# A change to a kernel

A Trainium2 kernel in raw Bass. Each change is traced through the code before it is run; then its result is given, and at the end why.

## The inputs

From the reference program:

~~~python
D_MODEL = 2048
BATCH = 1
SEQ = 1024
DEPTH = 1
DEC_BATCH = 8
DEC_SEQ = 8
PAST_LEN = 1024
PAGE_SIZE = 128
HEAD_DIM = 128
DIL_PAIRS = ((128, 1), (512, 4), (2048, 16))
N_GROUPS_A = len(DIL_PAIRS)
HEADS_PER_GROUP_A = 4
N_QH_A = N_GROUPS_A * HEADS_PER_GROUP_A
N_KVH_A = HEADS_PER_GROUP_A
WIDTH_A = HEADS_PER_GROUP_A * HEAD_DIM
WINDOW_MAX = 2048
N_QH_B = 8
N_KVH_B = 2
WIDTH_B = N_QH_B * HEAD_DIM
N_IDX_HEADS = 4
IDX_DIM = 64
TOPK_MAX = 256
BLOCK = 128
ROPE_THETA = 10000.0
EPS = 1e-6
SPLIT_SIZES = (N_QH_A * HEAD_DIM, N_KVH_A * HEAD_DIM, N_KVH_A * HEAD_DIM, WIDTH_A,
               N_QH_B * HEAD_DIM, N_KVH_B * HEAD_DIM, N_KVH_B * HEAD_DIM, WIDTH_B,
               N_IDX_HEADS * IDX_DIM, IDX_DIM, N_IDX_HEADS, D_MODEL, D_MODEL)
D_IN = sum(SPLIT_SIZES)
kernel_name = 'hybrid_dilated_dsa_gated_decode_step'
_drawn_inputs = setup_inputs
def setup_inputs(seed: int = 0) -> dict:
    key = jax.random.key(seed)
    ks = jax.random.split(key, 20)
    n_pages = PAST_LEN // PAGE_SIZE
    n_pool = (5 * DEC_BATCH * n_pages + 3) // 4
    win_buf = min(WINDOW_MAX, PAST_LEN)
    def nrm(k, shape, s=1.0):
        return s * jax.random.normal(k, shape, jnp.float32)
    page_table = jax.random.permutation(ks[7], n_pool)[: DEC_BATCH * n_pages].reshape(DEC_BATCH, n_pages).astype(jnp.int32)
    return {
        'x_prompt': nrm(ks[0], (BATCH, SEQ, D_MODEL)),
        'x_sample': nrm(ks[1], (DEC_BATCH, DEC_SEQ, D_MODEL)),
        'cache_win_k': nrm(ks[2], (DEPTH, DEC_BATCH, win_buf, N_KVH_A, HEAD_DIM)),
        'cache_win_v': nrm(ks[3], (DEPTH, DEC_BATCH, win_buf, N_KVH_A, HEAD_DIM)),
        'cache_k': nrm(ks[4], (DEPTH, n_pool, PAGE_SIZE, N_KVH_B, HEAD_DIM)),
        'cache_v': nrm(ks[5], (DEPTH, n_pool, PAGE_SIZE, N_KVH_B, HEAD_DIM)),
        'cache_idx_k': nrm(ks[6], (DEPTH, n_pool, PAGE_SIZE, IDX_DIM)),
        'page_table': page_table,
        'c_prompt': nrm(ks[8], (BATCH, D_MODEL)),
        'c_sample': nrm(ks[9], (DEC_BATCH, D_MODEL)),
        'g_norm': 1.0 + nrm(ks[10], (DEPTH, D_MODEL), 0.02),
        'w_ada': nrm(ks[11], (DEPTH, D_MODEL, 3 * D_MODEL), D_MODEL ** -0.5),
        'b_ada': nrm(ks[12], (DEPTH, 3 * D_MODEL), 0.02),
        'w_in': nrm(ks[13], (DEPTH, D_MODEL, D_IN), D_MODEL ** -0.5),
        'w_pa': nrm(ks[14], (DEPTH, WIDTH_A, D_MODEL), WIDTH_A ** -0.5),
        'w_pb': nrm(ks[15], (DEPTH, WIDTH_B, D_MODEL), WIDTH_B ** -0.5),
        'w_out': nrm(ks[16], (DEPTH, D_MODEL, D_MODEL), D_MODEL ** -0.5),
        'g_final': 1.0 + nrm(ks[17], (D_MODEL,), 0.02),
    }
def setup_inputs(seed=0):
    import zlib
    import numpy as np
    out = dict(_drawn_inputs(seed))
    spreads = {}
    factors = {'g_norm': 3.166, 'g_final': 2.826}
    for name, (base, spread) in spreads.items():
        noise = np.random.default_rng([zlib.crc32(name.encode()), seed]).standard_normal(out[name].shape)
        drawn = base * np.exp(spread * noise) if base else spread * noise
        out[name] = __import__('jax').numpy.asarray(drawn.astype(out[name].dtype))
    for name, factor in factors.items():
        out[name] = (out[name] * factor).astype(out[name].dtype)
    return out
~~~

## The kernel

This version passes the check below. Parts that the changes do not touch are left out, as marked.

~~~python
from contextlib import ExitStack
import numpy as np
import concourse.bass as bass
from concourse import mybir
F32 = mybir.dt.float32
F32R = mybir.dt.float32r
BF16 = mybir.dt.bfloat16
I32 = mybir.dt.int32
ALU = mybir.AluOpType
ACT = mybir.ActivationFunctionType
AX = mybir.AxisListType.X
P = 128
D = 2048
KT = D // P
SEQ = 1024
NB, NT = 8, 8
SMP = NB * NT
TOK = SEQ + SMP
QT = SEQ // P
TT = QT + 1
# ... lines 21 to 41 left out
T_G = N_IDX + N_MAIN
# ... lines 43 to 50 left out
        half = dim // 2
# ... lines 52 to 66 left out
    rows = np.arange(P)
# ... lines 68 to 97 left out
def need(eng, sem, value):
    if not (isinstance(value, int) and value <= 0):
        eng.wait_ge(sem, value)
def decode_step(nc, ins, outs, scr):
    ctx = ExitStack()
    with ctx:
        base = (nc.sbuf_base + 63) // 64 * 64
        def at(name, shape, dt, off):
            return nc.alloc_sbuf_tensor_at(name, shape, dt, offset=base + off)
        def sem(name):
            return ctx.enter_context(nc.semaphore(name))
        banks = ctx.enter_context(nc.psum_tensor("banks", [P, 8, 512], F32))
        ident = at("ident", [P, P], F32, 0)
        identb = at("identb", [P, P], BF16, 512)
        mod_t = at("mod_t", [P, 48, 9], F32, 768)
# ... lines 113 to 115 left out
        ssum = at("ssum", [P, 16], F32, 3328)
        rstd = at("rstd", [P, 16], F32, 3392)
        epst = at("epst", [P, 1], F32, 3456)
# ... lines 119 to 214 left out
        x_tiles = [(ins["x_prompt"][0, t * P:(t + 1) * P, :], P) for t in range(QT)]
# ... lines 216 to 218 left out
        def load_tile(sp, t, src, width=P):
# ... lines 220 to 223 left out
        def split_hi(act, t, par, width=P):
# ... lines 225 to 231 left out
        def split_lo(dve, t, par, width=P):
# ... lines 233 to 236 left out
        def products(pe, t, par, width=P):
# ... lines 238 to 247 left out
        IDX_BANKS = ((0, 1, 2), (4, 5, 6), (3, 0, 1))
# ... lines 249 to 304 left out
        def leave_act(act, t, par, earlier, func, b0=0):
# ... lines 306 to 310 left out
        def leave_rotated(dve, t, par, earlier, rotated, half, rows=P, plain=0, between=None):
# ... lines 312 to 340 left out
        IDX_SRC = [(w_in[:, COL_QI:COL_QI + P], P), (w_in[:, COL_QI + P:COL_QI + 2 * P], P),
# ... lines 342 to 349 left out
        ROWS_OF = lambda t: SMP if t == QT else P
        WIDTH_OF = lambda t: TOK if t == QT else (t + 1) * P
        pick_bank = lambda n: 3 * (n % 2) if PICKS[n // IH] == QT else 2 * (n % 4)
        X_ROWS = lambda s: SMP if s == 0 else P
        X_COLS = lambda s: slice(SEQ, TOK) if s == 0 else slice((s - 1) * P, s * P)
        X_BANK = (4, 5, 6, 2)
        HIDDEN = 4 * TT
        A0 = H_HI
# ... lines 358 to 471 left out
        K_PART = lambda x: slice(x * 2 * P, (x + 1) * 2 * P)
        SPLIT = 2
        K_HI_STEPS = {13: 1, 16: 2, 19: 3, 22: 0}
        K_LO_STEPS = {13: 1, 16: 2, 19: 3, 24: 0}
# ... lines 476 to 682 left out
            def turn(t, kind):
                rows, bank = ROWS_OF(t), turned_bank(t, kind)
                if kind == 3:
                    nc.tensor.transpose(banks[0:rows, bank, 0:ID], kiT[:, t * P:t * P + rows], ident[0:ID, 0:ID])\
                        .then_inc(kv_turned, 1)
                    return
                for src, h0, n, c0 in (((k_t, 0, HA, 0),), ((v_t, 0, HA, 0),), ((k_t, HA, KVB, 0), (v_t, HA, KVB, 256)))[kind]:
                    for h in range(n):
                        nc.tensor.transpose(banks[0:rows, bank, c0 + h * P:c0 + (h + 1) * P],
                                            src[:, h0 + h, t * P:t * P + rows], ident[:])
# ... lines 693 to 843 left out
        TA = NKA // P
# ... lines 845 to 876 left out
        MXB, NMB, LA, LB, RA, RB = 1, 7, 8, 9, 10, 11
# ... lines 878 to 891 left out
        os_out = sem("os_out")
# ... lines 893 to 910 left out
        KEY_BANK = (6, 7, 4, 5, 6, 7, 6, 7, 0, 1)
# ... lines 912 to 921 left out
        def load_rows(sp, b, par, win, pool, landed, win_free=0, pages_free=0):
# ... lines 923 to 1090 left out
        def pe_sample(pe):
            def turn_keys(s, par, groups):
                for j in groups:
# ... lines 1094 to 1101 left out
                    for q in range(4):
# ... lines 1103 to 1108 left out
                        tr = nc.tensor.transpose(banks[:, KEY_BANK[j], q * P:(q + 1) * P], src, ident[:])
# ... lines 1110 to 1120 left out
            def body(b, par, half, last):
# ... lines 1122 to 1125 left out
                for a, z, bank in ((0, 512, 0), (512, NKA, 1), (NKA, NKA + SMP, 1)):
                    c0 = a - 512 * bank
# ... lines 1128 to 1133 left out
                for a, z, bank in ((0, 512, 0), (512, NKA, 1), (NKA, NKA + SMP, 1)):
                    c0 = a - 512 * bank
                    mask = mask_sb[:, a:z] if a < NKA else maskn[:, par, :]
                    mm = nc.tensor.matmul(banks[:, bank, c0:c0 + z - a], identb[:], mask, start=False, stop=True,
# ... lines 1138 to 1145 left out
                for a, z, bank in strips():
                    if bank and not last:
                        pe.wait_ge(kp_dve, b * KC + (KC + bank))
# ... lines 1149 to 1154 left out
                for a, z, bank in strips():
                    mm = nc.tensor.matmul(banks[0:SMP, 3 + bank, 0:z - a], rep_own[:, par, :], keep_sb[:, a:z],
                                          start=False, stop=True, skip_group_check=True)
                mm.then_inc(sb_done, 1)
# ... lines 1159 to 1162 left out
                for c in range(TA + 1):
                    n = min(P, NKA + SMP - c * P)
                    tr = nc.tensor.matmul(banks[0:n, 6, c * 32:(c + 1) * 32], pa_s[:, c * P:c * P + n], same[:, 0:32],
                                          start=True, stop=True)
                tr.then_inc(pa_turned, 1)
                pe.wait_ge(eb_done, b + 1)
                if not first:
                    pe.wait_ge(os_out, b)
# ... lines 1171 to 1179 left out
                else:
                    pe.wait_ge(v_next_landed[par], (half + par) * RAW)
# ... lines 1182 to 1184 left out
                for c in range(TA + 1):
                    for h in range(HA):
                        v = win_v[par][:, c, h * HD:(h + 1) * HD] if c < TA else v_tok[0:SMP, QT, h * HD:(h + 1) * HD]
                        mm = nc.tensor.matmul(banks[32 * h:32 * h + 32, 1, 0:HD], pa_t[0:P if c < TA else SMP, c, :],
                                              v, start=(c == 0), stop=(c == TA), skip_group_check=True)
                mm.then_inc(pva_done, 1)
                pe.wait_ge(pb_out, b + 1)
                for c in range(PAGES + 1):
                    for kv in range(KVB):
                        c0 = (HA + kv) * HD
                        v = pool_v[par][:, c, kv * HD:(kv + 1) * HD] if c < PAGES else v_tok[0:SMP, QT, c0:c0 + HD]
                        w = pb_t[0:P if c < PAGES else SMP, c, kv * 32:(kv + 1) * 32]
                        mm = nc.tensor.matmul(banks[32 * kv:32 * kv + 32, 3, 0:HD], w, v, start=(c == 0),
                                              stop=(c == PAGES), skip_group_check=True)
                mm.then_inc(so_done, 1)
# ... lines 1200 to 1203 left out
        COLS = ((0, 3 * P), (3 * P, 6 * P), (6 * P, TOK))
        WN = [b - a for a, b in COLS]
        NP = [min(b, SEQ) - a for a, b in COLS]
        TILES = ((0, 1, 2), (3, 4, 5), (6, 7, 8))
        NCH = len(COLS)
        CW = 3 * P
        o_hi = at("o_hi", [P, KO, CW], F32R, A0)
# ... lines 1211 to 1225 stand in the diff
        oz_landed = sem("oz_landed")
        og_set = sem("og_set")
        o_hi_set = sem("o_hi_set")
        o_lo_set = sem("o_lo_set")
# ... lines 1230 to 1246 stand in the diff
        y_norm = sem("y_norm")
# ... lines 1248 to 1256 stand in the diff
        def quads(eng, body, alone):
            i = 0
            while i < 4:
                j = i + 1
                if i not in alone:
                    while j < 4 and j not in alone:
                        j += 1
                if j == i + 1:
                    for u in range(4):
                        body(4 * i + u, u, i)
                else:
                    with eng.Fori(i, j) as r:
# ... lines 1269 to 1274 stand in the diff
            nc.vector.tensor_tensor(o_lo[:, ks, 0:n], o_raw[:, ks, 0:n], o_hi[:, ks, 0:n], ALU.subtract)\
                .then_inc(o_lo_set, 1)
        def higher_o(act, ch, g):
            act.wait_ge(og_set, 3 * ch + g + 1)
            ks, n = slice(4 * g, 4 * g + 4), WN[ch]
            nc.scalar.copy(o_hi[:, ks, 0:n], o_raw[:, ks, 0:n]).then_inc(o_hi_set, 1)
        def load_oz(sp, ch):
            (a, b), np_ = COLS[ch], NP[ch]
            if ch:
                sp.wait_ge(prod_done, 2 * KT * (ch - 1) + KT)
            sp.dma_start(o_raw[:, :, 0:np_], scr["att"][:, :, a:a + np_].rearrange("m p n -> p m n"))\
                .then_inc(oz_landed, 16)
            for k0, first, n in ((0, T_ZA, KA), (KA, T_ZB, KB_)):
                sp.dma_start(z_raw[:, k0:k0 + n, 0:b - a], scr["proj"][first:first + n, :, a:b]
                             .rearrange("m p n -> p m n")).then_inc(oz_landed, 16)
        def sp_merge(sp):
            sp.wait_ge(so_done, NB - 1)
            sp.wait_ge(prep_set, 6 * NB)
            for ch, (a, b) in enumerate(COLS):
                n = b - a
                def load_merge(c, u, q):
                    cols, s, mi = bass.ds(c * P, P), c + 2 * KT * ch, c + KT * ch
                    need(sp, u_lo_set, s - 3)
# ... lines 1298 to 1344 stand in the diff
                np_ = NP[ch]
                if np_ < WN[ch]:
                    pool.wait_ge(os_out, NB)
                    nc.gpsimd.tensor_tensor(o_raw[:, :, np_:WN[ch]], o_s[:], z_raw[:, :, np_:WN[ch]], ALU.mult)
                for g in range(3):
                    for k in range(4 * g, 4 * g + 4):
                        each = nc.gpsimd.tensor_tensor(o_raw[:, k, 0:np_], o_raw[:, k, 0:np_], z_raw[:, k, 0:np_], ALU.mult)
                    each.then_inc(og_set, 1)
            gated_o(0)
            for ch in range(NCH):
                if ch + 1 < NCH:
                    gated_o(ch + 1)
                    for j, t in enumerate(TILES[ch]):
                        pool.wait_ge(y_norm, t + 1)
                        pool.dma_start(y_tiles[t][0], y_row[0:ROWS_OF(t), j, :]).then_inc(y_stored, 16)
            pool.wait_ge(y_stored, 16 * 3 * (NCH - 1))
            pool.wait_ge(kv_stored, 16 * 10)
        def act_merge(act):
            def split(s, u, q, ks):
                act.wait_ge(u_landed[u], q * 32 + 32)
                need(act, prod_done, s - 1)
                if isinstance(s, int) and s == 1:
                    act.wait_ge(la_sum, NB)
                nc.scalar.copy(u_hi[u % 2][:, 0:ks, :], u_raw[:, u, 0:ks, :]).then_inc(u_hi_set, 1)
# ... lines 1369 to 1384 stand in the diff
                                     scale=1.0 / D).then_inc(y_root, 1)
            for ch in range(NCH):
                def merge_step(c, u, q):
                    split(c + 2 * KT * ch, u, q + 8 * ch, KO)
                    if isinstance(c, int) and ch + c == 0:
                        for g in (1, 2):
# ... lines 1391 to 1420 stand in the diff
                nc.vector.tensor_tensor(u_lo[u % 2][:, 0:ks, :], u_raw[:, u, 0:ks, :], u_hi[u % 2][:, 0:ks, :],
# ... lines 1422 to 1430 stand in the diff
                nc.vector.tensor_tensor(m_raw[:, bass.ds(c, 1), 0:n].rearrange("p o n -> p (o n)"), ga, gb, ALU.add)\
# ... lines 1432 to 1466 stand in the diff
                dve.wait_ge(y_rstd, ch + 1)
                dve.wait_ge(small_in, 128)
            def normal(ch, j):
                t = TILES[ch][j]
                rows = ROWS_OF(t)
                for i in range(2):
                    part = y_row[0:rows, j, i * (D // 2):(i + 1) * (D // 2)]
# ... lines 1474 to 1493 stand in the diff
                        for g in (1, 2):
                            lower_o(dve, 0, g)
# ... lines 1496 to 1550 stand in the diff
                    if before:
                        before(k)
                    nc.tensor.matmul(dst, u_hi[par][:, k, :], hi[:, k, 0:n], start=(k == (whole or ks)[0]), stop=False)
                    nc.tensor.matmul(dst, u_hi[par][:, k, :], lo[:, k, 0:n], start=False, stop=False)
# ... lines 1555 to 1575 stand in the diff
                    if isinstance(c, int) and c == 0 and ch == 0:
                        pe.wait_ge(o_row_set, 2 * NB - 1)
# ... lines 1578 to 1607 stand in the diff
            dve.drain()
            nc.vector.match_replace(work[:], best8[:], work[:], TAKEN)
            dve.drain()
        def picked(dve, picks):
            nc.vector.tensor_scalar(work[:], work[:], TAKEN, None, ALU.not_equal).then_inc(mask_picked, 1)
            dve.wait_ge(mask_picked, 2 * picks - 1)
            nc.vector.tensor_scalar(work[:], work[:], -BIG, None, ALU.mult).then_inc(mask_picked, 1)
        def own_queries(act):
            act.wait_ge(idx_zeroed, 1)
            act.wait_ge(rot_set, 6)
            for h in range(IH):
                src = qi_t[ID * (h % 2):ID * (h % 2) + ID, h // 2, SEQ:TOK].rearrange(
                    "p (j b t) -> p j b t", b=2, t=NT)
                for b in range(2):
                    last = nc.scalar.copy(qi_own[ID * b:ID * b + ID, h, :, b * NT:(b + 1) * NT], src[:, :, b, :])
            last.then_inc(own_set, 1)
        def index_scores(dve):
# ... lines 1625 to 1630 left out
            for j, t in enumerate(PICKS):
# ... lines 1632 to 1638 left out
                for h in range(IH):
                    dve.wait_ge(relu_set, n + 1)
                    need(dve, acc_step, n)
                    if h == 0:
                        nc.vector.tensor_scalar(out, relu_s[:, n % 2, 0:width], wi_tok[:, t, h:h + 1], None,
                                                ALU.mult).then_inc(acc_step, 1)
                    else:
                        nc.vector.scalar_tensor_tensor(out=out, in0=relu_s[:, n % 2, 0:width],
                                                       scalar=wi_tok[:, t, h:h + 1], in1=out, op0=ALU.mult,
                                                       op1=ALU.add).then_inc(acc_step, 1)
# ... lines 1649 to 1652 left out
                nc.vector.tensor_tensor(tail, tail, own[:], ALU.add).then_inc(acc_set, 1)
        @block.sync
        def _(sp):
# ... lines 1656 to 1660 left out
            sp.dma_start(x_in[0][0:SMP, :], x_tiles[QT][0]).then_inc(x_landed[0], 16)
            def load_x(s):
# ... lines 1663 to 1665 left out
                sp.dma_start(x_in[s % 3][:], x_tiles[s - 1][0]).then_inc(x_landed[s % 3], 16)
            def load_ada(n):
# ... lines 1668 to 1670 left out
                c0 = n % 2 * D + n // 2 * ADA_C
# ... lines 1672 to 1768 left out
        def _(act):
            act.wait_ge(small_in, 80)
            nc.scalar.activation(c_silu[:], c_rows[:], ACT.Silu).then_inc(c_act, 1)
            def square(s):
                act.wait_ge(x_landed[s % 3], 16 * (s // 3 + 1))
                nc.scalar.activation(x_sq[0:X_ROWS(s), :], x_in[s % 3][0:X_ROWS(s), :], ACT.Square,
                                     accum_out=ssum[0:X_ROWS(s), s % 3:s % 3 + 1]).then_inc(x_ssum, 1)
# ... lines 1776 to 2127 left out
def kernel(**inputs):
# ... lines 2129 to 2136 left out
    for name, a in given.items():
        arrays[f"in_{name}"] = a
        ins[name] = nc.dram_tensor(f"in_{name}", a.shape, _mybir.dt.from_np(a.dtype), kind="ExternalInput").ap()
    for name, shape in _OUTS:
        outs[name] = nc.dram_tensor(f"out_{name}", shape, _mybir.dt.float32, kind="ExternalOutput").ap()
    scr = {name: nc.dram_tensor(f"scratch_{name}", shape, _mybir.dt.float32, kind="Internal").ap()
           for name, shape in _SCRATCH}
# ... lines 2144 to 2146 left out
~~~

## The check

Each version is built for the chip and then run in the instruction-level simulator with its race detector on. The run must end, and the outputs must be finite and agree with the reference within bounds. A version can fail by a data race, a semaphore race, a deadlock, NaN or inf, wrong values, a read of memory that it has not written, or a refusal by the build. The simulator fills memory that was never written with NaN and refuses most reads of bytes that still belong to an earlier tile.

## Change 1, to the kernel above

~~~diff
--- before.py
+++ after.py
@@ -1211,15 +1211,21 @@
         z_raw = at("z_raw", [P, KO, CW], F32, A0)
         o_lo = at("o_lo", [P, KO, CW], F32R, A0 + 18432)
         o_raw = at("o_raw", [P, KO, CW], F32, A0 + 18432)
-        r_col = at("r_col", [P, 2, CW], F32, A0 + 36864)
-        sq_out = at("sq_out", [P, 3, P], F32, A0 + 52224)
-        sq_sum = at("sq_sum", [P, KT, 3], F32, A0 + 47744)
+        GN = 4
+        GW = D // GN
+        KQ = KT // 4
+        gate_p = [at(f"gate_p{i}", [P, GW], F32, A0 + off) for i, off in enumerate((36864, 150016, 152064, 154112))]
+        gate_s = at("gate_s", [P, D], F32, A0)
+        gate_nat = at("gate_nat", [9, D], F32, A0 + 119296)
+        low_s = at("low_s", [SMP, GW], F32, A0 + 205312)
+        sq_out = at("sq_out", [P, GW], BF16, A0 + 38912)
+        sq_sum = at("sq_sum", [P, 3, GN], F32, A0 + 47744)
         g_row = [at(f"g_row{i}", [P, D // 2], F32, off) for i, off in enumerate((A0 + 40448, A0 + 48128))]
         m_hi = at("m_hi", [P, KT, CW], F32R, A0 + 70144)
         m_lo = at("m_lo", [P, KT, CW], F32R, A0 + 94720)
         m_raw = at("m_raw", [P, KT, CW], F32, A0 + 94720)
         y_row = at("y_row", [P, 3, D], F32, A0 + 119296)
-        gates = at("gates", [P, 4, 2, CW], F32, A0 + 143872)
+        gates = at("gates", [P, 2, 2, CW], F32, A0 + 143872)
         u_raw = at("u_raw", [P, 4, KT, P], F32, A0 + 156160)
         u_hi = [at(f"u_hi{i}", [P, KT, P], F32R, off) for i, off in enumerate((A0 + 197120, A0 + 188928))]
         u_lo = [at(f"u_lo{i}", [P, KT, P], F32R, off) for i, off in enumerate((A0 + 53760, A0 + 61952))]
@@ -1230,17 +1236,20 @@
         u_landed = [sem(f"u_landed{i}") for i in range(4)]
         u_hi_set = sem("u_hi_set")
         u_lo_set = sem("u_lo_set")
-        gate_landed = [sem(f"gate_landed{i}") for i in range(4)]
+        gate_landed = [sem(f"gate_landed{i}") for i in range(2)]
+        gate_turned = sem("gate_turned")
+        gate_copied = sem("gate_copied")
+        gate_moved = sem("gate_moved")
         prod_done = sem("prod_done")
         u_out = sem("u_out")
         m_set = sem("m_set")
         m_hi_set = sem("m_hi_set")
         m_lo_set = sem("m_lo_set")
-        y_out = sem("y_out")
-        r_turned = sem("r_turned")
+        r_done = sem("r_done")
+        r_gated = sem("r_gated")
         r_added = sem("r_added")
         r_squared = sem("r_squared")
-        x_row_landed = sem("x_row_landed")
+        rows_moved = sem("rows_moved")
         y_ssum = sem("y_ssum")
         y_root = sem("y_root")
         y_rstd = sem("y_rstd")
@@ -1248,9 +1257,10 @@
         y_stored = sem("y_stored")
         y_gained = sem("y_gained")
         y_scaled = sem("y_scaled")
-        y_last = sem("y_last")
-        TURN_AT = 11
-        GAINED = 12 * P
+        GAINED = 3 * GW
+        BY_SCALAR = 2 * GW
+        GROUP_BANKS = ((4, 5, 6), (7, 0, 1), (4, 5, 6), (7, 2, 3))
+        OUT = NCH - 1
         w_pa, w_pb, w_out = ins["w_pa"][0], ins["w_pb"][0], ins["w_out"][0]
         y_tiles = [(outs["y_prompt"][0, t * P:(t + 1) * P, :], P) for t in range(QT)]
         y_tiles.append((outs["y_sample"].rearrange("b t d -> (b t) d"), SMP))
@@ -1269,6 +1279,8 @@
                         for u in range(4):
                             body(4 * r + u, u, r)
                 i = j
+        def wide(tile):
+            return tile.rearrange("p k n -> p (k n)").rearrange("p (k n) -> p k n", n=GW) if len(tile.shape) == 3 else tile
         def lower_o(dve, ch, g):
             dve.wait_ge(o_hi_set, 3 * ch + g + 1)
             ks, n = slice(4 * g, 4 * g + 4), WN[ch]
@@ -1298,47 +1310,53 @@
                     for k0, k1, w in ((0, KA, w_pa), (KA, KO, w_pb)):
                         sp.dma_start(u_raw[:, u, k0:k1, :], w[:, cols].rearrange("(k p) n -> p k n", p=P))\
                             .then_inc(u_landed[u], 16)
-                    need(sp, m_set, mi - 3)
+                    need(sp, m_set, mi - 1)
                     for x in range(2):
-                        sp.dma_start(gates[:, u, x, 0:n], scr["proj"][bass.ds(c + (T_G + x * KT), 1)][0][:, a:b])\
-                            .then_inc(gate_landed[u], 16)
-                def load_out(c, u, q):
-                    cols, s = bass.ds(c * P, P), c + (2 * KT * ch + KT)
-                    sp.wait_ge(u_lo_set, s - 3)
-                    for k0 in (0, KT // 2):
-                        sp.dma_start(u_raw[:, u, k0:k0 + KT // 2, :],
-                                     w_out[k0 * P:(k0 + KT // 2) * P, cols].rearrange("(k p) n -> p k n", p=P))\
-                            .then_inc(u_landed[u], 16)
-                    if isinstance(c, int) and c == 3 and ch + 1 < NCH:
-                        load_oz(sp, ch + 1)
+                        sp.dma_start(gates[:, u % 2, x, 0:n], scr["proj"][bass.ds(c + (T_G + x * KT), 1)][0][:, a:b])\
+                            .then_inc(gate_landed[u % 2], 16)
+                def load_out(s):
+                    g, kq = s // KQ, s % KQ
+                    sp.wait_ge(u_lo_set, 2 * KT * ch + KT + s - 3)
+                    for x in (0, 2):
+                        rows = slice((KQ * kq + x) * P, (KQ * kq + x + 2) * P)
+                        sp.dma_start(wide(u_raw[:, s % 4])[:, x:x + 2, :],
+                                     w_out[rows, g * GW:(g + 1) * GW].rearrange("(k p) n -> p k n", p=P))\
+                            .then_inc(u_landed[s % 4], 16)
                 quads(sp, load_merge, (0,))
                 sp.wait_ge(prod_done, 1)
+                if ch == 0:
+                    sp.wait_ge(gate_copied, 2)
+                    sp.dma_start(scr["resid"][0:9, :], gate_nat[:]).then_inc(gate_moved, 16)
+                    sp.wait_ge(gate_moved, 16)
+                    for g in range(GN):
+                        sp.dma_start(gate_p[g][:], scr["resid"][NB:NB + 1, g * GW:(g + 1) * GW].to_broadcast([P, GW]))\
+                            .then_inc(gate_moved, 16)
                 need(sp, y_stored, 16 * 3 * ch)
                 whole = NP[ch] // P
                 sp.dma_start(y_row[:, 0:whole, :], ins["x_prompt"][0, a:a + NP[ch], :].rearrange("(t p) n -> p t n", p=P))\
-                    .then_inc(x_row_landed, 16)
+                    .then_inc(rows_moved, 16)
                 if whole < 3:
-                    sp.dma_start(y_row[0:SMP, 2, :], x_tiles[QT][0]).then_inc(x_row_landed, 16)
+                    sp.dma_start(y_row[0:SMP, 2, :], x_tiles[QT][0]).then_inc(rows_moved, 16)
                 if ch == 0:
                     for i in range(2):
                         sp.dma_start(g_row[i][:], ins["g_final"][i * (D // 2):(i + 1) * (D // 2)]
                                      .rearrange("(o n) -> o n", o=1).to_broadcast([P, D // 2])).then_inc(small_in, 16)
-                quads(sp, load_out, (0,))
-            done = TT - 3
-            half = GAINED // 2
-            for x in range(2):
-                sp.wait_ge(y_norm, done + x + 1)
-                sp.dma_start(y_tiles[TT - 3][0][:, x * half:(x + 1) * half], y_row[:, 0, x * half:(x + 1) * half])\
-                    .then_inc(y_last, 16)
-            sp.wait_ge(y_scaled, 1)
-            sp.dma_start(y_tiles[TT - 2][0][:, 0:GAINED], y_row[:, 1, 0:GAINED]).then_inc(y_last, 16)
-            for j in range(2):
-                sp.wait_ge(y_norm, done + j + 3)
-                sp.dma_start(y_tiles[TT - 3 + j][0][:, GAINED:D], y_row[:, j, GAINED:D]).then_inc(y_last, 16)
-            sp.wait_ge(y_scaled, 2)
-            sp.wait_ge(y_norm, done + 5)
-            sp.dma_start(y_tiles[TT - 1][0], y_row[0:SMP, 2, :]).then_inc(y_last, 16)
-            sp.wait_ge(y_last, 16 * 6)
+                for unit in range(KT):
+                    load_out(unit)
+                    if unit == 3 and ch + 1 < NCH:
+                        load_oz(sp, ch + 1)
+                    if unit == 3 and ch == OUT:
+                        sp.wait_ge(prod_done, 2 * KT * ch + KT)
+                        for x in range(2):
+                            for b in range(NB):
+                                r0 = x * SMP + b * NT
+                                sp.dma_start(gate_s[r0:r0 + NT, :], scr["resid"][b:b + 1, :].to_broadcast([NT, D]))\
+                                    .then_inc(gate_moved, 16)
+            for j, t in enumerate(TILES[OUT]):
+                sp.wait_ge(y_scaled, j + 1)
+                sp.wait_ge(y_norm, TT - 3 + j + 1)
+                sp.dma_start(y_tiles[t][0], y_row[0:ROWS_OF(t), j, :]).then_inc(rows_moved, 16)
+            sp.wait_ge(rows_moved, 16 * (NCH + 1 + 3))
         def pool_merge(pool):
             def gated_o(ch):
                 pool.wait_ge(oz_landed, 48 * (ch + 1))
@@ -1369,16 +1387,14 @@
             def upper(ch, c):
                 act.wait_ge(m_set, c + (KT * ch + 1))
                 nc.scalar.copy(m_hi[:, bass.ds(c, 1), 0:WN[ch]], m_raw[:, bass.ds(c, 1), 0:WN[ch]]).then_inc(m_hi_set, 1)
-            def squares(ch, c):
-                act.wait_ge(r_added, c + (KT * ch + 1))
-                if isinstance(c, int) and c == 0 and ch:
+            def squares(ch, g, j):
+                rows = ROWS_OF(TILES[ch][j])
+                act.wait_ge(r_added, 3 * GN * ch + 3 * g + j + 1)
+                if ch and g == 0 and j == 0:
                     act.wait_ge(y_ssum, ch)
-                need(act, r_squared, c + KT * ch)
-                for j, t in enumerate(TILES[ch]):
-                    rows = ROWS_OF(t)
-                    last = nc.scalar.activation(sq_out[0:rows, j, :], y_row[0:rows, j, bass.ds(c * P, P)], ACT.Square,
-                                                accum_out=sq_sum[0:rows, bass.ds(c, 1), j])
-                last.then_inc(r_squared, 1)
+                need(act, r_squared, 3 * GN * ch + 3 * g + j)
+                nc.scalar.activation(sq_out[0:rows, :], y_row[0:rows, j, g * GW:(g + 1) * GW], ACT.Square,
+                                     accum_out=sq_sum[0:rows, j, g:g + 1]).then_inc(r_squared, 1)
             def root(ch):
                 act.wait_ge(y_ssum, ch + 1)
                 nc.scalar.activation(rstd[:, 3 * ch:3 * ch + 3], ssum[:, 3 * ch:3 * ch + 3], ACT.Sqrt, bias=epst[:],
@@ -1391,30 +1407,45 @@
                             higher_o(act, 0, g)
                     if not isinstance(c, int) or c >= 2:
                         upper(ch, c - 2)
+                    if isinstance(c, int) and ch == 0 and c in (1, 2):
+                        act.wait_ge(gate_turned, c)
+                        nc.scalar.copy(gate_nat[:, (c - 1) * 2 * GW:c * 2 * GW],
+                                       banks[0:9, 4:6, :].rearrange("p b n -> p (b n)")).then_inc(gate_copied, 1)
                     if isinstance(c, int) and ch:
-                        if c <= 2:
-                            squares(ch - 1, KT - 3 + c)
+                        if c == 1:
+                            squares(ch - 1, GN - 1, 0)
+                            squares(ch - 1, GN - 1, 1)
+                        if c == 2:
+                            squares(ch - 1, GN - 1, 2)
                         if c == 3:
                             root(ch - 1)
-                def out_step(c, u, q):
-                    split(c + (2 * KT * ch + KT), u, q + (8 * ch + 4), KT)
-                    if isinstance(c, int) and c < 2:
+                def out_step(c):
+                    g, kq = c // KQ, c % KQ
+                    split(c + (2 * KT * ch + KT), c % 4, g + (8 * ch + 4), KT)
+                    if c < 2:
                         upper(ch, KT - 2 + c)
-                    if not isinstance(c, int) or c >= 3:
-                        squares(ch, c - 3)
-                    if isinstance(c, int) and 12 <= c < 15 and ch + 1 < NCH:
+                    if g and kq == 1:
+                        squares(ch, g - 1, 0)
+                        squares(ch, g - 1, 1)
+                    if g and kq == 2:
+                        squares(ch, g - 1, 2)
+                    if 12 <= c < 15 and ch + 1 < NCH:
                         higher_o(act, ch + 1, c - 12)
                 quads(act, merge_step, (0,))
-                quads(act, out_step, (0, 3))
-            for c in range(KT - 3, KT):
-                squares(NCH - 1, c)
-            root(NCH - 1)
-            act.wait_ge(y_rstd, NCH)
-            act.wait_ge(y_gained, 6)
-            for j in (1, 2):
-                t = TILES[NCH - 1][j]
-                part = y_row[0:ROWS_OF(t), j, 0:GAINED]
+                for unit in range(KT):
+                    out_step(unit)
+            def scaled(j):
+                t = TILES[OUT][j]
+                act.wait_ge(y_rstd, OUT + j + 1)
+                act.wait_ge(y_gained, 6)
+                part = y_row[0:ROWS_OF(t), j, 0:BY_SCALAR]
                 nc.scalar.activation(part, part, ACT.Copy, scale=rstd[0:ROWS_OF(t), t:t + 1]).then_inc(y_scaled, 1)
+            for j, t in enumerate(TILES[OUT]):
+                squares(OUT, GN - 1, j)
+                act.wait_ge(y_ssum, OUT + j + 1)
+                nc.scalar.activation(rstd[:, t:t + 1], ssum[:, t:t + 1], ACT.Sqrt, bias=epst[:], scale=1.0 / D)\
+                    .then_inc(y_root, 1)
+                scaled(j)
         def dve_merge(dve):
             def split(s, u, ks):
                 dve.wait_ge(u_hi_set, s + 1)
@@ -1422,9 +1453,9 @@
                                         ALU.subtract).then_inc(u_lo_set, 1)
             def merge(ch, c, u, q):
                 n, mi = WN[ch], c + KT * ch
-                dve.wait_ge(gate_landed[u], q * 32 + 32)
+                dve.wait_ge(gate_landed[u % 2], q * 64 + (32 + 32 * (u // 2)))
                 dve.wait_ge(prod_done, c + (2 * KT * ch + 1))
-                ga, gb = gates[:, u, 0, 0:n], gates[:, u, 1, 0:n]
+                ga, gb = gates[:, u % 2, 0, 0:n], gates[:, u % 2, 1, 0:n]
                 nc.vector.tensor_tensor(ga, banks[:, 2 * (u % 2), 0:n], ga, ALU.mult)
                 nc.vector.tensor_tensor(gb, banks[:, 2 * (u % 2) + 1, 0:n], gb, ALU.mult).then_inc(u_out, 1)
                 dve.wait_ge(u_out, mi + 1)
@@ -1432,35 +1463,51 @@
                     .then_inc(m_set, 1)
             def lower(ch, c):
                 dve.wait_ge(m_hi_set, c + (KT * ch + 1))
-                at_c = (slice(None), bass.ds(c, 1), slice(0, WN[ch]))
-                nc.vector.tensor_tensor(m_lo[at_c], m_raw[at_c], m_hi[at_c], ALU.subtract).then_inc(m_lo_set, 1)
-            def gated(ch, c, par):
-                n, np_, oi = WN[ch], NP[ch], c + KT * ch
-                dve.wait_ge(prod_done, c + (2 * KT * ch + KT + 1))
-                need(dve, r_turned, oi - 1)
-                gate = mod_t[:, bass.ds(c + 2 * KT, 1), :].rearrange("p o n -> p (o n)")
-                if np_ < n:
-                    nc.vector.tensor_tensor(r_col[:, par, np_:n].rearrange("p (b t) -> p b t", b=NB),
-                                            banks[:, 4 + par, np_:n].rearrange("p (b t) -> p b t", b=NB),
-                                            gate[:, 0:NB, None].to_broadcast([P, NB, NT]), ALU.mult)
-                nc.vector.tensor_scalar(r_col[:, par, 0:np_], banks[:, 4 + par, 0:np_], gate[:, 8:9], None, ALU.mult)\
-                    .then_inc(y_out, 1)
-            def add_rows(ch, c, par):
-                dve.wait_ge(r_turned, c + (KT * ch + 1))
-                if isinstance(c, int) and c == 0:
-                    dve.wait_ge(x_row_landed, 16 * (ch + 1) + 16 * (ch == NCH - 1))
-                whole = NP[ch] // P
-                dst = y_row[:, 0:whole, bass.ds(c * P, P)]
-                last = nc.vector.tensor_tensor(dst, banks[:, 6 + par, 0:whole * P].rearrange("p (t n) -> p t n", n=P),
-                                               dst, ALU.add)
-                if whole < 3:
-                    dst = y_row[0:SMP, 2, bass.ds(c * P, P)]
-                    last = nc.vector.tensor_tensor(dst, banks[0:SMP, 6 + par, 2 * P:3 * P], dst, ALU.add)
-                last.then_inc(r_added, 1)
+                n = NP[ch]
+                k = bass.ds(c, 1)
+                if n < WN[ch]:
+                    nc.vector.tensor_tensor(m_hi[:, k, n + SMP:n + 2 * SMP], m_raw[:, k, n:n + SMP], m_hi[:, k, n:n + SMP],
+                                            ALU.subtract)
+                nc.vector.tensor_tensor(m_lo[:, k, 0:n], m_raw[:, k, 0:n], m_hi[:, k, 0:n], ALU.subtract)\
+                    .then_inc(m_lo_set, 1)
+            def mults(ch, g, j):
+                return 3 * GN * ch + 3 * g + j + 1 + (g if ch == OUT else 0)
+            def gated(ch, g, j):
+                bank, cols = GROUP_BANKS[g][j], slice(g * GW, (g + 1) * GW)
+                rows = ROWS_OF(TILES[ch][j])
+                if j < 2:
+                    dve.wait_ge(r_done, 2 * GN * ch + 2 * g + j + 1)
+                else:
+                    dve.wait_ge(prod_done, 2 * KT * ch + KT + KQ * (g + 1))
+                if ch + g + j == 0:
+                    dve.wait_ge(gate_moved, 16 * (1 + GN))
+                if g + j == 0:
+                    dve.wait_ge(rows_moved, 16 * (ch + 1) + 16 * (ch == OUT))
+                if rows < P:
+                    if g == 0:
+                        dve.wait_ge(gate_moved, 16 * (1 + GN + 2 * NB))
+                    nc.vector.tensor_tensor(low_s[:], banks[SMP:P, bank, :], gate_s[SMP:P, cols], ALU.mult)
+                    nc.vector.tensor_tensor(banks[0:SMP, bank, :], banks[0:SMP, bank, :], gate_s[0:SMP, cols], ALU.mult)\
+                        .then_inc(r_gated, 1)
+                else:
+                    nc.vector.tensor_tensor(banks[:, bank, :], banks[:, bank, :], gate_p[g][:], ALU.mult)\
+                        .then_inc(r_gated, 1)
+            def add_rows(ch, g, j):
+                bank, rows = GROUP_BANKS[g][j], ROWS_OF(TILES[ch][j])
+                dst = y_row[0:rows, j, g * GW:(g + 1) * GW]
+                dve.wait_ge(r_gated, mults(ch, g, j))
+                if rows < P:
+                    nc.vector.tensor_tensor(low_s[:], low_s[:], dst, ALU.add).then_inc(r_gated, 1)
+                    dve.wait_ge(r_gated, mults(ch, g, j) + 1)
+                    nc.vector.tensor_tensor(dst, banks[0:rows, bank, :], low_s[:], ALU.add).then_inc(r_added, 1)
+                else:
+                    nc.vector.tensor_tensor(dst, banks[0:rows, bank, :], dst, ALU.add).then_inc(r_added, 1)
+            def rows_in(ch, g, j):
+                gated(ch, g, j)
+                add_rows(ch, g, j)
             def sum_rows(ch):
-                dve.wait_ge(r_squared, KT * (ch + 1))
-                nc.vector.tensor_reduce(ssum[:, 3 * ch:3 * ch + 3], sq_sum[:].rearrange("p c t -> p t c"), AX, ALU.add)\
-                    .then_inc(y_ssum, 1)
+                dve.wait_ge(r_squared, 3 * GN * (ch + 1))
+                nc.vector.tensor_reduce(ssum[:, 3 * ch:3 * ch + 3], sq_sum[:], AX, ALU.add).then_inc(y_ssum, 1)
             def inverse(ch):
                 dve.wait_ge(y_root, ch + 1)
                 nc.vector.reciprocal(rstd[:, 3 * ch:3 * ch + 3], rstd[:, 3 * ch:3 * ch + 3]).then_inc(y_rstd, 1)
@@ -1474,20 +1521,18 @@
                     last = nc.vector.scalar_tensor_tensor(out=part, in0=part, scalar=rstd[0:rows, t:t + 1],
                                                           in1=g_row[i][0:rows, :], op0=ALU.mult, op1=ALU.mult)
                 last.then_inc(y_norm, 1)
-            def gained(j, c0, c1):
-                rows = ROWS_OF(TILES[NCH - 1][j])
+            def gained(j, g0, g1):
+                rows = ROWS_OF(TILES[OUT][j])
                 dve.wait_ge(small_in, 128)
-                dve.wait_ge(r_squared, KT * (NCH - 1) + c1)
-                part = y_row[0:rows, j, c0 * P:c1 * P]
-                nc.vector.tensor_tensor(part, part, g_row[c0 // 8][0:rows, c0 % 8 * P:(c1 - c0 // 8 * 8) * P], ALU.mult)\
+                dve.wait_ge(r_squared, 3 * GN * OUT + 3 * g1)
+                part = y_row[0:rows, j, g0 * GW:g1 * GW]
+                nc.vector.tensor_tensor(part, part, g_row[g0 // 2][0:rows, g0 % 2 * GW:(g1 - g0 // 2 * 2) * GW], ALU.mult)\
                     .then_inc(y_gained, 1)
             for ch in range(NCH):
                 def merge_step(c, u, q):
                     first = isinstance(c, int)
                     if not first or c >= 2:
                         merge(ch, c - 2, (u - 2) % 4, q + (4 * ch - (u < 2)))
-                    elif ch:
-                        gated(ch - 1, KT - 2 + c, c % 2)
                     split(c + 2 * KT * ch, u, KO)
                     if first and c == 0 and ch == 0:
                         rows_out(dve, NB - 1)
@@ -1496,55 +1541,57 @@
                     if not first or c >= 2:
                         lower(ch, c - 2)
                     if first and ch:
-                        if c <= 2:
-                            add_rows(ch - 1, KT - 3 + c, (c + 1) % 2)
+                        if c == 0:
+                            for j in range(3):
+                                rows_in(ch - 1, GN - 1, j)
                         if c == 3:
                             sum_rows(ch - 1)
                         if c == 4:
                             inverse(ch - 1)
                         if 4 <= c < 7:
                             normal(ch - 1, c - 4)
-                def out_step(c, u, q):
-                    first = isinstance(c, int)
-                    if first and c < 2:
+                def out_step(c):
+                    g, kq = c // KQ, c % KQ
+                    if c < 2:
                         merge(ch, KT - 2 + c, 2 + c, 4 * ch + 3)
-                    else:
-                        gated(ch, c - 2, u % 2)
-                    split(c + (2 * KT * ch + KT), u, KT)
-                    if first and c < 2:
+                    split(c + (2 * KT * ch + KT), c % 4, KT)
+                    if c < 2:
                         lower(ch, KT - 2 + c)
-                    if not first or c >= 3:
-                        add_rows(ch, c - 3, (u + 1) % 2)
-                    if first and 12 < c and ch + 1 < NCH:
+                    if g and kq == 0:
+                        rows_in(ch, g - 1, 0)
+                        rows_in(ch, g - 1, 1)
+                    if g and kq == 1:
+                        rows_in(ch, g - 1, 2)
+                    if 12 < c and ch + 1 < NCH:
                         lower_o(dve, ch + 1, c - 13)
-                    if first and 12 <= c < 15 and ch + 1 == NCH:
-                        gained(c - 12, 0, 8)
-                    if first and c == 15 and ch + 1 == NCH:
-                        for j in range(3):
-                            gained(j, 8, 12)
+                    if ch == OUT and c in (11, 12, 13):
+                        gained(c - 11, 0, 2)
+                    if ch == OUT and c in (14, 15):
+                        for j in ((0, 1), (2,))[c - 14]:
+                            gained(j, 2, 3)
                 quads(dve, merge_step, (0, 1) if ch else (0,))
                 if ch == 0:
                     outputs_out(dve, NB - 1, 6)
-                quads(dve, out_step, (0, 3))
-            ch = NCH - 1
-            gated(ch, KT - 2, 0)
-            add_rows(ch, KT - 3, 1)
-            add_rows(ch, KT - 2, 0)
-            gated(ch, KT - 1, 1)
-            add_rows(ch, KT - 1, 1)
-            sum_rows(ch)
-            inverse(ch)
-            dve.wait_ge(y_gained, 6)
-            for x in range(2):
-                part = y_row[:, 0, x * (GAINED // 2):(x + 1) * (GAINED // 2)]
-                nc.vector.tensor_scalar(part, part, rstd[:, TILES[ch][0]:TILES[ch][0] + 1], None, ALU.mult)\
-                    .then_inc(y_norm, 1)
-            for j, t in enumerate(TILES[ch]):
+                for unit in range(KT):
+                    out_step(unit)
+            def last_rows(j):
+                t = TILES[OUT][j]
                 rows = ROWS_OF(t)
+                rows_in(OUT, GN - 1, j)
+                dve.wait_ge(r_squared, 3 * GN * OUT + 3 * (GN - 1) + j + 1)
+                nc.vector.tensor_reduce(ssum[0:rows, t:t + 1], sq_sum[0:rows, j, :], AX, ALU.add).then_inc(y_ssum, 1)
+                dve.wait_ge(y_root, OUT + j + 1)
+                nc.vector.reciprocal(rstd[0:rows, t:t + 1], rstd[0:rows, t:t + 1]).then_inc(y_rstd, 1)
+                dve.wait_ge(y_rstd, OUT + j + 1)
+                dve.wait_ge(y_gained, 6)
+                part = y_row[0:rows, j, BY_SCALAR:GAINED]
+                nc.vector.tensor_scalar(part, part, rstd[0:rows, t:t + 1], None, ALU.mult)
                 part = y_row[0:rows, j, GAINED:D]
                 nc.vector.scalar_tensor_tensor(out=part, in0=part, scalar=rstd[0:rows, t:t + 1],
                                                in1=g_row[1][0:rows, GAINED - D // 2:D // 2], op0=ALU.mult, op1=ALU.mult)\
                     .then_inc(y_norm, 1)
+            for j in range(3):
+                last_rows(j)
         def pe_merge(pe, turn_outputs):
             def three_passes(dst, par, ks, n, hi, lo, before=None, whole=None):
                 for k in ks:
@@ -1555,21 +1602,21 @@
                     mm = nc.tensor.matmul(dst, u_lo[par][:, k, :], hi[:, k, 0:n], start=False,
                                           stop=(k == (whole or ks)[-1]))
                 return mm
-            def turn(ch, c, par):
-                oi = c + KT * ch
-                pe.wait_ge(y_out, oi + 1)
-                need(pe, r_added, oi - 1)
-                for j, t in enumerate(TILES[ch]):
-                    rows = ROWS_OF(t)
-                    tr = nc.tensor.transpose(banks[0:rows, 6 + par, j * P:(j + 1) * P],
-                                             r_col[:, par, j * P:j * P + rows], ident[:])
-                tr.then_inc(r_turned, 1)
+            def turn_gates(x):
+                if x:
+                    pe.wait_ge(gate_copied, x)
+                for k in range(KT // 2):
+                    tr = nc.tensor.transpose(banks[0:9, 4 + k // 4, k % 4 * P:(k % 4 + 1) * P],
+                                             mod_t[:, 2 * KT + x * (KT // 2) + k, :], ident[:])
+                tr.then_inc(gate_turned, 1)
             for ch in range(NCH):
                 n = WN[ch]
                 def merge(c, u, q):
                     par, mi = u % 2, c + KT * ch
                     if isinstance(c, int) and c == 0:
                         pe.wait_ge(o_lo_set, 3 * ch + 3 if ch else 1)
+                    if isinstance(c, int) and c == 1 and ch:
+                        pe.wait_ge(r_added, 3 * GN * ch)
                     pe.wait_ge(u_lo_set, c + (2 * KT * ch + 1))
                     need(pe, u_out, mi - 1)
                     three_passes(banks[:, 2 * par, 0:n], par, range(KA), n, o_hi, o_lo)
@@ -1578,30 +1625,45 @@
                     three_passes(banks[:, 2 * par + 1, 0:n], par, range(KA, KO), n, o_hi, o_lo,
                                  (lambda k: pe.wait_ge(o_lo_set, k // 4 + 1)) if isinstance(c, int) and c + ch == 0 else None)\
                         .then_inc(prod_done, 1)
-                    if isinstance(c, int) and c == 0 and ch:
-                        turn(ch - 1, KT - 1, 1)
                     if isinstance(c, int) and c == 0 and ch == 0:
                         pe.wait_ge(o_row_set, 2 * NB)
                         turn_outputs(6)
-                def project(c, u, q):
-                    par, oi = u % 2, c + KT * ch
-                    pe.wait_ge(u_lo_set, c + (2 * KT * ch + KT + 1))
-                    need(pe, y_out, oi - 1)
-                    first = isinstance(c, int) and c == 0
-                    if isinstance(c, int) and c == KT - 1:
-                        three_passes(banks[:, 4 + par, 0:n], par, range(TURN_AT), n, m_hi, m_lo, whole=range(KT))
-                        turn(ch, c - 1, 1 - par)
-                        three_passes(banks[:, 4 + par, 0:n], par, range(TURN_AT, KT), n, m_hi, m_lo, whole=range(KT))\
-                            .then_inc(prod_done, 1)
-                        return
-                    three_passes(banks[:, 4 + par, 0:n], par, range(KT), n, m_hi, m_lo,
-                                 (lambda k: pe.wait_ge(m_lo_set, KT * ch + k + 1)) if first else None)\
-                        .then_inc(prod_done, 1)
-                    if not first:
-                        turn(ch, c - 1, 1 - par)
+                    if isinstance(c, int) and c in (1, 2) and ch == 0:
+                        turn_gates(c - 1)
+                def project(s):
+                    g, kq, par = s // KQ, s % KQ, s % 2
+                    hi, lo = wide(u_hi[par][:]), wide(u_lo[par][:])
+                    pe.wait_ge(u_lo_set, 2 * KT * ch + KT + s + 1)
+                    for j, t in enumerate(TILES[ch]):
+                        dst = banks[:, GROUP_BANKS[g][j], :]
+                        if kq == 0:
+                            if g == 0:
+                                pe.wait_ge(os_out, NB)
+                                pe.wait_ge(gate_copied, 2)
+                                need(pe, r_added, 3 * GN * ch)
+                            else:
+                                need(pe, r_added, 3 * GN * ch + 3 * (g - 1) - 3 + j + 1)
+                                pe.wait_ge(u_out, KT * ch + (KT - 1 if g == 1 else KT))
+                        for x in range(KQ):
+                            k = KQ * kq + x
+                            first, last = k == 0, k == KT - 1
+                            if g == 0 and j == 0:
+                                pe.wait_ge(m_lo_set, KT * ch + k + 1)
+                            if ROWS_OF(t) < P:
+                                both = m_hi[:, k, j * P:(j + 1) * P]
+                                nc.tensor.matmul(dst, both, hi[:, x, :], start=first, stop=False)
+                                mm = nc.tensor.matmul(dst, both, lo[:, x, :], start=False, stop=last)
+                            else:
+                                high, low = m_hi[:, k, j * P:(j + 1) * P], m_lo[:, k, j * P:(j + 1) * P]
+                                nc.tensor.matmul(dst, high, hi[:, x, :], start=first, stop=False)
+                                nc.tensor.matmul(dst, low, hi[:, x, :], start=False, stop=False)
+                                mm = nc.tensor.matmul(dst, high, lo[:, x, :], start=False, stop=last)
+                        if kq == KQ - 1 and j < 2:
+                            mm.then_inc(r_done, 1)
+                    mm.then_inc(prod_done, 1)
                 quads(pe, merge, (0,))
-                quads(pe, project, (0, 3) if ch + 1 == NCH else (0,))
-            turn(NCH - 1, KT - 1, 1)
+                for unit in range(KT):
+                    project(unit)
         block = ctx.enter_context(nc.Block())
         def pick_round(dve):
             nc.vector.max(best8[:], work[:])
~~~

### Trace

1. Hunks in order.
 - Tiles: `r_col` goes. `gate_p`, `gate_s`, `gate_nat`, `low_s` arrive. `sq_out` becomes BF16, `sq_sum` becomes [P,3,4], `gates` shrinks to two slots.
 - Semaphores: `gate_turned`, `gate_copied`, `gate_moved`, `r_done`, `r_gated`, `rows_moved` replace `y_out`, `r_turned`, `x_row_landed`, `y_last` and two of `gate_landed`.
 - Constants: `GROUP_BANKS`, `OUT`, `GAINED` = 1536, `BY_SCALAR` = 1024; helper `wide`.
 - SP: two-slot gate loads, row-major `load_out`, gates through `scr["resid"]`, new final stores.
 - ACT: `squares(ch, g, j)`, gate copies, `scaled`, per-tile roots.
 - DVE: two-slot `merge`, `lower` packing sample lows into `m_hi`, `gated` in place in PSUM, `add_rows` from there into `y_row`, `gained`, `last_rows`.
 - PE: `turn_gates`, `project` with m stationary and w_out moving.

2. Space, relative to A0. `gates` is 2*2*384*4 = 6144 bytes, 143872 to 150016. `gate_p1..3` run to 156160, where `u_raw` starts. `gate_p0` is 36864 to 38912; `sq_out` is 1024 bytes to 39936, below `g_row0` at 40448. `low_s` is 205312 to 207360, just past `u_hi0`. `A0 = H_HI`, and H_HI is in left-out lines, so the total cannot be formed.

3. Is `gate_nat` (over `y_row`) clobbered early? SP waits `gate_copied` 2, stores it, waits `gate_moved` 16, and only then loads `y_row`. `gate_s` lies over `o_hi`; SP first waits `prod_done` 2*KT*ch+KT, so every merge product of the last chunk has been formed and `o_hi` has been read. `scr["resid"]` has its shape in left-out lines.

4. Gate slots. `need(sp, m_set, mi - 1)`: for c=2 the count is 1, so merge 0 has released slot 0. Waits are q*64+32 for u=0 and q*64+64 for u=2, 32 per visit; a chunk adds 256 = 4*64. DVE performs `merge(c-2)` before `split(c)`, and u_raw c is issued before SP's wait, so no cycle forms here.

5. `load_out`: unit s carries four k-blocks by 512 columns, two DMAs, 32 per slot. ACT waits q = g+8ch+4, matching four merge visits and g earlier output visits. `u_lo_set` s-3 frees slot s%4.

6. PSUM in `project`. Group 0 uses banks 4,5,6 after `os_out` NB, `gate_copied` 2 and `r_added` 12ch. Group 1 uses 7,0,1; `u_out` KT*ch+15 covers merge 14, the last user of 0 and 1. Group 2 waits for group 0's j. Group 3 uses 7,2,3 after `u_out` KT*ch+16. In the next chunk, banks 0 and 1 were freed by the r_added +6 wait of group 3, while merge 1 waits `r_added` 12*ch for banks 2 and 3. The bank reuse is ordered.

7. Arithmetic. Full tiles do high*hi + low*hi + high*lo. In chunk 2, WN=320 and NP=256: `lower` writes lows into `m_hi[320:384]`, inside CW=384, so `both` covers columns 256:384. PSUM rows 64:128 hold the low half; `low_s` takes them with both inputs starting at partition 64, one from PSUM and one from SBUF. The Trainium skill's VectorE page puts its hang on two SBUF inputs in different quadrants, which is not this case.

8. Counts. `r_gated` in OUT gets four per group; `mults` adds g, and j=2 waits one more. `gate_moved`: 16*(1+4) = 80, then 16*21. `rows_moved`: 16, 32, 64, end 112 = 16*(3+1+3). `y_gained` reaches 3+2+1 = 6. Does `low_s` get rewritten while read? ACT's `squares(g, 2)` waits `r_added`, and its next split feeds DVE's next split through `u_hi_set`, so the rewrite follows.

9. Deadlock in the first steps: ACT's copy at c=1 waits `gate_turned` 1, which PE issues after merge 1, needing only split 1. At c=2 the second transposes wait `gate_copied` 1, already given. No cycle.

10. `squares` for chunk 2, j=2, t=8: rows = 64, so `sq_sum[0:64, 2, g]` is written. For chunks 0 and 1 every tile has 128 rows, and `sum_rows` writes `ssum[:, 0:3]` and `ssum[:, 3:6]` on all partitions.

11. The tail no longer calls `sum_rows(OUT)`. The removed call wrote `ssum[:, 6:9]` on all 128 partitions, from `sq_sum[:]`, whose lower half in column 2 held finite values of earlier chunks. Its replacement is `nc.vector.tensor_reduce(ssum[0:rows, t:t + 1], sq_sum[0:rows, j, :], AX, ALU.add)`. For j=0 and 1, columns 6 and 7 get 128 rows; for j=2, column 8 gets only partitions 0:64.

12. ACT then runs `nc.scalar.activation(rstd[:, t:t + 1], ssum[:, t:t + 1], ACT.Sqrt, ...)`. It reads all 128 partitions of column 8. Who writes `ssum[64:128, 8]`? The printed opening phase writes `ssum[0:X_ROWS(s), s % 3:s % 3 + 1]`, columns 0 to 2 only. `sum_rows(0)` and `sum_rows(1)` reach column 5. No printed line reaches column 8 on the upper half. The tile sits at 3328 to 3392, next to `rstd`, outside the A0 region that phases reuse. A memset in left-out lines would close this, but the former code wrote each column in full and needed none.

13. Consequence: the Sqrt reads 64 never-written words, which the simulator holds as NaN, and puts NaN into `rstd[64:128, 8]`. The later reciprocal and scalings take only `0:rows`, so the output stays clean; the bad read happens all the same, on every schedule.

14. Remaining tail: `scaled(j)` handles columns 0:1024 and DVE 1024:1536 and 1536:2048, each after `y_rstd` OUT+j+1; `g_row[1][512:1024]` matches. SP waits both `y_scaled` and `y_norm` before each store.

15. Weighing: the waits, banks and values traced hold. The one certain fault is the last tile's root over 128 partitions of a column reduced on 64. It is a read of unwritten SBUF, with NaN as its product inside `rstd`. The forecast is a failure by that read, reached at the kernel's end after everything else has run.

Verdict before the run: it reads memory that it has not written, or goes out of bounds (chance of passing: 14 in 100).

### Result

The version read memory that it had not written, or went out of bounds.

~~~text
RuntimeError: Attempt to read data for sbuf tensor ssum_55 (id: 12) accessed memory that's partially uninitialized
~~~

## Trying a fix

Steps 11 and 12 found it. The message's `ssum_55` is tensor `ssum`: for t = 8, `last_rows` reduces into partitions 0 to 63 of column 8, while the root in `act_merge` reads all 128. The root must use the tile's own rows in output, input and bias.

~~~diff
--- before.py
+++ after.py
@@ -1444,5 +1444,7 @@
                 squares(OUT, GN - 1, j)
                 act.wait_ge(y_ssum, OUT + j + 1)
-                nc.scalar.activation(rstd[:, t:t + 1], ssum[:, t:t + 1], ACT.Sqrt, bias=epst[:], scale=1.0 / D)\
+                rows = ROWS_OF(t)
+                nc.scalar.activation(rstd[0:rows, t:t + 1], ssum[0:rows, t:t + 1], ACT.Sqrt, bias=epst[0:rows, :],
+                                     scale=1.0 / D)\
                     .then_inc(y_root, 1)
                 scaled(j)
~~~

The root now reads exactly the partitions that the reduction of its tile wrote, 128 for j = 0 and 1 and 64 for j = 2. The reciprocal, `scaled` and both DVE scalings already take `0:rows`, so nothing needs the upper half of `rstd` column 8. No semaphore count or space changes. What remains is a fault hidden behind this read, in the last scalings, the final stores or the values; the traced counts there, such as `y_gained` 6, agree. Chance of passing: 88 in 100.

The patched version passed the check.

The run confirms that the narrowed root passes the whole check in the simulator; the patched version was not run on a chip. It cures the fault: the root no longer reads unwritten words. It adds no wait and gives up no overlap and no part of the change. The printed code shows no second place to mend: `root(ch)` reads columns that `sum_rows(ch)` writes on all partitions.

## Why change 1 failed

The check decides this case: the Sqrt's read of SBUF that was never written is refused, even though its result there goes unused. Before the change, `sum_rows` in the last chunk wrote `ssum[:, 6:9]` on all 128 partitions, and that protected the full-width read in `root`. By the printed code only the checker objects: the reciprocal and all three scalings (one on ACT, two on DVE) take `0:rows`, so no printed line uses the upper 64 words.

The trace in hindsight. The forecast was right, and steps 11 and 12 decided it. Step 12 left open a memset in unprinted lines; the message settles that none covered these words.

Step 13, "puts NaN into `rstd[64:128, 8]`", is false, as is its echo in step 15: the simulator refused the read and stopped. Step 15, "after everything else has run", is false: tile 8's reciprocal, scalings and store still follow the Sqrt. Step 9, "needing only split 1", is false: PE first passes `pe.wait_ge(o_row_set, 2 * NB)` and the `o_lo_set` waits of merge 0. Step 11's "lower half" is misnamed: the values of earlier chunks stood on partitions 64 to 127, which step 12 calls the upper half.

Step 2 rested on left-out lines for A0, step 3 for the shape of `scr["resid"]`; the patched version's pass supports both in the simulator.

To carry over. When a full-width reduction is split into per-tile ones that write only the rows of a short tile, check that every later reader of that column reads only rows that have been written. Either narrow the reader, with its output and bias to match, or write the other rows first.
